# A change to a kernel

A Trainium2 kernel in raw Bass. Each change is traced through the code before it is run; then its result is given, and at the end why.

## The inputs

From the reference program:

~~~python
D_MODEL = 1024
BATCH = 1
SEQ = 512
DEPTH = 2
HEAD_DIM = 64
MEM_LEN = 256
NORM_EPS = 1e-6
Q_BLOCK = 128
NEG_INF = -1e30
FORCE_SCORE = 1e9
NSA_HEADS = 8
NSA_KV_HEADS = 2
NSA_GROUP = NSA_HEADS // NSA_KV_HEADS
NSA_CMP_LEN = 32
NSA_CMP_STRIDE = 16
NSA_SEL_LEN = 64
NSA_TOP_N = 8
NSA_WINDOW = 512
NSA_Q_BLOCK = 64
SWA_HEADS = 8
SWA_KV_HEADS = 2
SWA_GROUP = SWA_HEADS // SWA_KV_HEADS
SWA_WINDOW = 128
MLA_HEADS = 8
MLA_Q_RANK = 256
MLA_KV_RANK = 128
MLA_NOPE_DIM = 64
MLA_ROPE_DIM = 32
MLA_V_DIM = 64
ROPE_THETA = 10000.0
FOX_HEADS = 8
XA_HEADS = 4
N_BRANCH = 4
BRANCH_WIDTH = 512
D_FF = ((8 * D_MODEL + 3 * 256 - 1) // (3 * 256)) * 256
NSA_Q_COLS = NSA_HEADS * HEAD_DIM
NSA_KV_COLS = NSA_KV_HEADS * HEAD_DIM
SWA_Q_COLS = SWA_HEADS * HEAD_DIM
SWA_KV_COLS = SWA_KV_HEADS * HEAD_DIM
FOX_COLS = FOX_HEADS * HEAD_DIM
IN_COLS = sum(IN_SPLITS)
kernel_name = "hybrid_nsa_swa_mla_fox_gated_trunk"
~~~

The reference program's inputs, by name, type and shape:

~~~text
x: float32 [1, 512, 1024]
mem: float32 [1, 256, 1024]
positions: int32 [1, 512]
mix_norm_pre: float32 [2, 1024]
w_in: float32 [2, 1024, 4032]
nsa_cmp_w: float32 [2, 2, 32, 64, 64]
nsa_cmp_pe: float32 [2, 2, 32, 64]
swa_sinks: float32 [2, 8]
mla_q_norm: float32 [2, 256]
mla_w_q_up: float32 [2, 256, 768]
mla_kv_norm: float32 [2, 128]
mla_w_kv_up: float32 [2, 128, 1024]
fox_f_bias: float32 [2, 8]
w_branch: float32 [2, 4, 512, 1024]
w_gate: float32 [2, 4, 1024, 1024]
w_out: float32 [2, 1024, 1024]
mix_norm_post: float32 [2, 1024]
xa_norm_pre: float32 [2, 1024]
xa_mem_norm: float32 [2, 1024]
xa_w_q: float32 [2, 1024, 256]
xa_w_kv: float32 [2, 1024, 512]
xa_w_o: float32 [2, 256, 1024]
xa_norm_post: float32 [2, 1024]
ffn_norm_pre: float32 [2, 1024]
ffn_w_in: float32 [2, 1024, 5632]
ffn_w_out: float32 [2, 2816, 1024]
ffn_norm_post: float32 [2, 1024]
~~~

## The kernel

This version passes the check below. Parts that the changes do not touch are left out, as marked.

~~~python
import math
from contextlib import ExitStack
import concourse.bass as bass
import numpy as np
from concourse import mybir
from concourse.alu_op_type import AluOpType as ALU
F32 = mybir.dt.float32
F32R = mybir.dt.float32r
I32 = mybir.dt.int32
ACT = mybir.ActivationFunctionType
P = 128
S = 512
NT = S // P
D = 1024
KT = D // P
# ... lines 16 to 19 left out
HD = 64
H = 8
# ... lines 22 to 27 left out
ROT = 32
QR, KVR = 256, 128
BW = 512
# ... lines 31 to 34 left out
NO_SINK = 3e38
CREDIT = 2
RING = 4
_cols = np.cumsum([0, 512, 128, 128, 128, 128, 128, 128, 24, 512, 128, 128, 256, 128, 32, 512, 512, 512, 8]).tolist()
(C_NQ, C_NKC, C_NVC, C_NKS, C_NVS, C_NKW, C_NVW, C_NG, C_SQ, C_SK, C_SV,
# ... lines 40 to 45 stand in the diff
        out[name] = at
        at += n
    return out, at
UNITS = [("misc", 1), ("nsa", 10), ("gate0", 8), ("swa", 6), ("br0", 4), ("gate1", 8), ("mla", 3), ("br1", 4),
         ("qup", 2), ("kvup", 2), ("gate2", 8), ("br2", 4), ("fox", 12), ("gate3", 8), ("br3", 4), ("wout", 8),
         ("xq", 2), ("xkv", 4), ("xo", 2), ("ffin", 2 * FK), ("ffout", 3 * KT)]
UB, NU = offsets(UNITS)
CHUNKS = [("misc", 1), ("nsa", 10), ("cmp", 2), ("gate0", 8), ("swa", 6), ("br0", 8), ("gate1", 8), ("mla", 3),
          ("br1", 8), ("qup", 8), ("kvup", 8), ("gate2", 8), ("br2", 8), ("fox", 12), ("gate3", 8), ("br3", 8),
          ("wout", 8), ("xq", 2), ("xkv", 4), ("xo", 8), ("ffin", 2 * FK), ("ffout", KT)]
CB, NCH = offsets(CHUNKS)
PASSES = [("cmp", 8), ("sel", 8), ("win", 8), ("swa", 8), ("mla", 8), ("fox", 8), ("xa", XH)]
# ... lines 58 to 85 left out
RB, NRS = offsets(RESIDS)
# ... lines 87 to 91 left out
PJ_KV, PJ_N = 8, 16
# ... lines 93 to 101 left out
class Pass:
    def __init__(self, name, grouped=False, slopes=False, sink=False, gate=None, filler=(), heads=H):
        self.name, self.grouped, self.slopes, self.sink = name, grouped, slopes, sink
        self.gate, self.filler, self.heads = gate, filler, heads
# ... lines 106 to 116 left out
    def q_chunk(self, n):
        return SWA_AT[n] if self.name == "swa" else n
    def keys(self, i):
# ... lines 120 to 123 left out
        lo = max(i - 1, 0) if self.name == "swa" else 0
        return lo * P, (i + 1 - lo) * P
    def tiles(self, i):
        k0, w = self.keys(i)
        return (1, w) if w < P else (w // P, P)
    def slope(self, h):
# ... lines 130 to 136 stand in the diff
    def staged_at(self, n):
        span = self.steps // dict(ITEMS)[self.name]
        return 0 if n == 1 else span * (n - 1) + 1
def whole(name):
    return [(name, k) for k in range(dict(UNITS)[name])]
CMP = Pass("cmp", grouped=True, slopes=True, gate=0, filler=whole("gate0")[:5])
SEL = Pass("sel", grouped=True, slopes=True, gate=1, filler=whole("gate0")[5:] + whole("swa")[:2])
WIN = Pass("win", grouped=True, slopes=True, gate=2, filler=whole("swa")[2:])
SWA = Pass("swa", grouped=True, slopes=True, sink=True, filler=whole("gate1") + whole("mla"))
MLA = Pass("mla", filler=whole("gate2"))
FOX = Pass("fox", filler=whole("gate3"))
XA = Pass("xa", heads=XH)
def build(nc, x, mem, positions, mix_norm_pre, w_in, nsa_cmp_w, nsa_cmp_pe, swa_sinks, mla_q_norm, mla_w_q_up,
# ... lines 150 to 152 left out
    with ctx:
        def sb(name, shape, dt=F32, stack=ctx):
            return stack.enter_context(nc.sbuf_tensor(name, shape, dt))
        def sem(name):
            return ctx.enter_context(nc.semaphore(name))
# ... lines 158 to 164 left out
        ring = sb("ring", [P, RING, S])
        work, squares = ring[:, 0:2, :], ring[:, 2:4, :]
        ident = sb("ident", [P, P])
        ones = sb("ones", [P, P])
        dist = sb("dist", [P, (NT * (NT + 1) // 2) * P])
# ... lines 170 to 178 stand in the diff
        head_sink = sb("head_sink", [P, L * H, 2])
        head_now = sb("head_now", [P, H, 2])
        evac_scale = sb("evac_scale", [P, 2, 12])
        pick = sb("pick", [P, H], F32R)
        with ExitStack() as norms:
# ... lines 184 to 186 left out
        gate_tanh = sb("gate_tanh", [P, NT, 3 * H])
        coef = sb("coef", [P, 3, NT, H])
# ... lines 189 to 200 left out
        acc = [ctx.enter_context(nc.psum_tensor(f"acc{k}", [P, S], F32)) for k in range(2)]
# ... lines 202 to 204 left out
        with ExitStack() as st:
# ... lines 206 to 212 left out
            ang = sb("ang", [R_END, 3, S], stack=st)
            mem_ms = sb("mem_ms", [P, 3, MT], stack=st)
        with ExitStack() as st:
# ... lines 216 to 219 left out
            q_hi = sb("q_hi", [P, 2, S], F32R, st)
            q_lo = sb("q_lo", [P, 2, S], F32R, st)
            k_hi = sb("k_hi", [P, 2, S], F32R, st)
            k_lo = sb("k_lo", [P, 2, S], F32R, st)
# ... lines 224 to 227 left out
            with ExitStack() as mix:
                proj = sb("proj", [P, PJ_N, S], F32, mix)
# ... lines 230 to 239 left out
        block_in = [proj[:, c:c + 2, :].rearrange("p a b -> p (a b)").rearrange("p (l c) -> p l c", l=CMP_LEN)
                    for c in (14, 12)]
        m_f32 = wide_flat[:, 0:KT * M].rearrange("p (k m) -> p k m", k=KT)
        y_nsa = proj[:, 11:15, :]
        vc_feat = proj[:, 10, 0:NCP]
        logit, cum, exp_neg, softplus = (proj[0:H, 12 + n, :] for n in range(4))
        diag = squares[:, 0, :]
# ... lines 247 to 252 stand in the diff
        part_ready = sem("part_ready")
        acc_free = [sem(f"acc_free{k}") for k in range(2)]
        q_high = sem("q_high")
        qk_ready = sem("qk_ready")
        kg_high = sem("kg_high")
# ... lines 258 to 290 left out
        rope = sem("rope")
        rot_high = sem("rot_high")
# ... lines 293 to 309 left out
        s_far = sem("s_far")
        s_dist = sem("s_dist")
        s_masked = sem("s_masked")
        s_mem = sem("s_mem")
        s_mem_rstd = sem("s_mem_rstd")
# ... lines 315 to 320 stand in the diff
            w = ps.keys(i)[1]
            if ps is CMP:
                return dist_cmp[:, i, :]
            if ps is SWA:
# ... lines 325 to 327 left out
            if ps is XA:
# ... lines 329 to 332 left out
        def unit_at(l, u, j):
            return l * NU + 2 * j + u
# ... lines 335 to 340 left out
        def wait_chunk_read(eng, l, name, c):
            c += CB[name]
            wait_apart(eng, acc_free[c % 2], free_at(l, c, 1, 0) + 1)
        def wait_chunk(eng, l, name, k, j, n):
            q = SHAPE[name.rstrip("0123")][0]
            if n == q - 1:
                eng.wait_ge(w_used, unit_at(l, UB[name] + k, j) + 3)
            else:
                eng.wait_ge(part_ready, l * NPT + (2 * (q - 1)) * j + (PTB[name] + k * (q - 1) + n + 1))
        def units(eng, name, body, first=0, count=None):
            n = (dict(UNITS)[name] if count is None else count)
            if n // 2 > 1:
                with eng.Fori(0, n // 2) as j:
                    body(first, j)
                    body(first + 1, j)
            elif n // 2 == 1:
                body(first, 0)
# ... lines 358 to 365 stand in the diff
        block = ctx.enter_context(nc.Block())
        @block.sync
        def _(sp):
            sp.dma_start(x_tok, x[0].rearrange("(t p) d -> p t d", p=P)).then_inc(s_in, 16)
            sp.dma_start(mem_in[:, :, :], mem[0].rearrange("(t p) d -> p t d", p=P)).then_inc(s_in, 16)
            w_in_v = w_in.rearrange("l (k p) n -> l p k n", p=P)
            gate_v = w_gate.rearrange("l b (k p) n -> l b p k n", p=P)
            branch_v = w_branch.rearrange("l b (k p) n -> l b p k n", p=P)
            q_up_v = mla_w_q_up.rearrange("l (k p) n -> l p k n", p=P)
# ... lines 375 to 381 left out
            def slot(u, kts, cols):
                return w_f32[:, u % 2, 0:kts * cols].rearrange("p (k n) -> p k n", k=kts)
            def load(l, name, k, j, src, kts, cols):
                u = UB[name] + k
                sp.wait_ge(w_ready, unit_at(l, u, j) + 1)
                sp.dma_start(slot(u, kts, cols), src).then_inc(w_raw[u % 2], 16)
            sp.wait_ge(s_slot, 1)
            with sp.Fori(0, L) as l:
                u = UB["misc"]
                sp.wait_ge(w_ready, unit_at(l, u, 0) + 1)
                s3 = slot(u, KT, P)
                sp.dma_start(s3[:, :, R_R:R_END], w_in_v[l, :, :, C_MKR:C_FQ]).then_inc(w_raw[u % 2], 16)
# ... lines 394 to 399 stand in the diff
                    units(sp, name, body)
                def gate(b):
                    w_cols(gate_v[l, b], f"gate{b}", 0)
                def branch(b):
                    def body(k, j):
                        load(l, f"br{b}", k, j, branch_v[l, b, :, :, bass.ds(k * 256 + j * 512, 256)], BW // P, 256)
                    units(sp, f"br{b}", body)
                w_cols(w_in_v[l], "nsa", C_NQ)
                gate(0)
                w_cols(w_in_v[l], "swa", C_SQ)
                branch(0)
# ... lines 411 to 418 stand in the diff
                w_cols(w_in_v[l], "fox", C_FQ)
                gate(3)
                branch(3)
                w_cols(out_v[l], "wout", 0)
                w_cols(xq_v[l], "xq", 0)
                w_cols(xkv_v[l], "xkv", 0)
                units(sp, "xo", lambda k, j: load(l, "xo", k, j, xo_v[l, :, :, k * 512:(k + 1) * 512], 2, 512))
                units(sp, "ffin", lambda k, j: load(l, "ffin", k, j, ff_in_v[l, :, :, bass.ds(k * FF + j * P, P)],
                                                    KT, P))
                with sp.Fori(0, KT // 2) as c:
                    for half in range(2):
                        k0 = 0
                        for n, kts in enumerate(FF_UNITS):
                            load(l, "ffout", 3 * half + n, 3 * c,
                                 ff_out_v[l, :, k0:k0 + kts, bass.ds(c * (2 * P) + half * P, P)], kts, P)
                            k0 += kts
            for t in range(NT):
                sp.wait_ge(s_act, KT + 2 * (t + 1))
                sp.dma_start(out[0].rearrange("(t p) d -> p t d", p=P)[:, t, :], x_tok[:, t, :]).then_inc(s_out, 16)
            sp.wait_ge(s_out, 16 * NT)
        @block.gpsimd
        def _(pool):
            pool.sem_inc(summed, CREDIT)
            pool.memset(w_f32[:, 0, :], 0.0).then_inc(s_slot, 1)
            with nc.allow_non_contiguous_dma(reason="small inputs"):
# ... lines 444 to 456 left out
                pool.dma_start(head_sink[:, :, 1],
                               swa_sinks.rearrange("(o l) h -> o (l h)", o=1).to_broadcast([P, L * H])).then_inc(s_rows, 16)
# ... lines 459 to 475 left out
            pool.memset(evac_scale[:, 1, 0:4], -(HD ** -0.5)).then_inc(s_scale, 1)
            pool.wait_ge(s_scale, 1)
            for c in range(4):
                pool.memset(evac_scale[0:HD, 0, c:c + 1], -(HD ** -0.5) / CMP.slope(2 * c))
                pool.memset(evac_scale[HD:P, 0, c:c + 1], -(HD ** -0.5) / CMP.slope(2 * c + 1)).then_inc(s_scale, 1)
# ... lines 481 to 505 left out
            def power(l, name):
                for c in range(dict(NORMS)[name]):
                    sq = l * NSQ + (SQB[name] + c)
                    pool.wait_ge(squared, sq + 1)
                    if c == 0:
                        nc.gpsimd.tensor_tensor(square_sum[:, :], squares[:, 0, :], zero[:, 0:1].to_broadcast([P, S]),
                                                ALU.add).then_inc(summed, 1)
                    else:
                        pool.wait_ge(summed, sq + 2)
                        nc.gpsimd.tensor_tensor(square_sum[:, :], square_sum[:, :], squares[:, c % 2, :],
                                                ALU.add).then_inc(summed, 1)
# ... lines 517 to 543 left out
        def _(act):
            def split_high_part(l, u, j):
                act.wait_ge(w_raw[u % 2], raw_at(l, u, j))
                act.wait_ge(w_used, unit_at(l, u, j) + 1)
                nc.scalar.activation(w_hi[:, u % 2, :], w_f32[:, u % 2, :], ACT.Copy).then_inc(w_high, 1)
            def next_unit(l, name, k, j):
                split_high_part(l, UB[name] + k + 1, j)
            def evac(l, name, k, j, n, out_ap, in_ap=None, func=ACT.Copy, scale=1.0):
# ... lines 552 to 555 left out
                nc.scalar.activation(out_ap, src, func, scale=scale).then_inc(acc_free[c % 2], 1)
            def project(l, name, to, scale=1.0, table=None):
                q = SHAPE[name][0]
                def body(k, j):
                    next_unit(l, name, k, j)
                    for n in range(q):
                        by = scale if table is None else evac_scale[:, table, bass.ds(2 * j + k, 1)]
                        evac(l, name, k, j, n, to(k * q + n, 2 * q * j), scale=by)
                units(act, name, body)
            def square_chunk(l, name, c, src, scale=1.0):
# ... lines 566 to 569 left out
                nc.scalar.activation(squares[:, c % 2, :], src, ACT.Square, scale=scale).then_inc(squared, 1)
            def split_chunk(l, name, c, dst, src):
                act.wait_ge(split_in, l * NSI + (SIB[name] + c + 1))
                nc.scalar.activation(dst, src, ACT.Copy).then_inc(split_high, 1)
            def norm_split(l, name, before):
                act.wait_ge(w_used, unit_at(l, UB[before], 0) + 2)
                for c in range(KT):
                    split_chunk(l, name, c, h_hi[:, c, :], work[:, c % 2, :])
            def turn_high_part(l, name, n, k, dst, src):
                t = l * NTN + n + (TB[name] + k)
                act.wait_ge(turned, t + 3)
                nc.scalar.activation(dst, src, ACT.Copy).then_inc(turn_high, 1)
# ... lines 582 to 586 left out
            def attend(l, ps, values, key_chunk=None):
# ... lines 588 to 590 left out
                buf = proj_x if ps is XA else proj
                keys = {"cmp": NCP, "xa": M}.get(ps.name, S)
                def copy_filler(n):
# ... lines 594 to 596 left out
                    elif name == "swa":
                        evac(l, name, k, 0, 0, proj[:, SWA_AT[k], :], scale=evac_scale[:, 0, k:k + 1])
                    else:
                        evac(l, name, k, 0, 0, wide[:, k, :], func=ACT.Tanh, scale=0.5)
                def split_group_keys():
                    if ps is CMP:
                        wait_chunk_read(act, l, "cmp", 0)
                    act.wait_ge(scored, st + 4 * NT)
                    for kv in range(KVH):
                        for half in range(2):
                            src = kg32[:, kv, :] if ps is CMP else proj[kv * HD:(kv + 1) * HD, key_chunk, :]
                            ins = nc.scalar.activation(k_hi[half * HD:(half + 1) * HD, kv, 0:keys], src, ACT.Copy)
                    ins.then_inc(kg_high, 1)
                def stage(n):
# ... lines 611 to 617 stand in the diff
                        nc.scalar.activation(q_hi[:, n % 2, :], buf[:, ps.q_chunk(n), :], ACT.Copy).then_inc(q_high, 1)
                def probabilities(s):
                    h, i = divmod(s, NT)
                    w = ps.keys(i)[1]
                    act.wait_ge(biased, st + (s + 3))
# ... lines 623 to 625 left out
                    nc.scalar.activation(ring[:, s % RING, 0:w], ring[:, s % RING, 0:w], ACT.Exp,
                                         bias=neg_max[:, s % 4:s % 4 + 1], scale=-1.0,
                                         accum_out=row_sum[:, s % 4:s % 4 + 1]).then_inc(exped, 1)
                def high(s):
                    n, rows = ps.tiles(s % NT)
# ... lines 631 to 633 left out
                def out_high_part(h):
                    if ps is WIN:
                        if h % 2:
                            act.wait_ge(head_done, l * NHD + (HB[ps.name] + h + 3))
                            nc.scalar.activation(y_hi[:, h // 2, :], y_nsa[:, h // 2, :], ACT.Copy).then_inc(out_high, 1)
                    elif ps.gate is None:
                        act.wait_ge(applied, st + (4 * h + 6))
                        nc.scalar.activation(y_hi[h % 2 * HD:(h % 2 + 1) * HD, h // 2, :], o_acc[h % 2][0:HD, :],
                                             ACT.Copy).then_inc(out_high, 1)
# ... lines 643 to 648 left out
                for s in range(ps.steps + 6):
# ... lines 650 to 656 left out
                    for n, (name, k) in enumerate(ps.filler):
                        if ps.copied_at(n) == s:
                            copy_filler(n)
                        if ps.split_at(n) == s:
                            next_unit(l, name, k, 0)
                    late = 8 if ps is WIN else 6
# ... lines 663 to 669 stand in the diff
                square_chunk(l, nm, c, acc[ch % 2][:, :], scale)
                nc.scalar.activation(wide[:, c, :], acc[ch % 2][:, :], ACT.Copy, scale=scale).then_inc(acc_free[ch % 2], 1)
            for c in range(KT):
                act.wait_ge(s_pe, c + 2)
# ... lines 674 to 683 stand in the diff
                    act.wait_ge(s_act, KT)
                    square_chunk(l, "mix_pre", c, trunk[:, c, :])
                norm_split(l, "mix_pre", "misc")
                next_unit(l, "misc", 0, 0)
                evac(l, "misc", 0, 0, 0, narrow[:, :])
                project(l, "nsa", lambda c, r_: proj[:, bass.ds(r_ + c, 1), :], table=0)
                act.wait_ge(ng_turned, l + 1)
                act.wait_ge(s_act, KT)
                nc.scalar.activation(gate_tanh[:, :, :], SUMS[:, 0:NT * 3 * H].rearrange("p (t g) -> p t g", t=NT),
                                     ACT.Tanh, scale=0.5).then_inc(ng_tanh, 1)
# ... lines 694 to 697 left out
                attend(l, SWA, ("v_swa", 1, P, NT), PJ_K["swa"])
                branch(l, 1)
                wait_chunk_read(act, l, "mla", 1)
                wait_chunk_read(act, l, "mla", 2)
                for c in range(2):
                    square_chunk(l, "mlaq", c, proj[:, LATENT_AT[c], :])
                for c in range(2):
# ... lines 705 to 715 stand in the diff
                act.wait_ge(forget, l * 9 + 2)
                nc.scalar.activation(exp_neg, logit, ACT.Exp, scale=-1.0).then_inc(forget_act, 1)
                act.wait_ge(forget_act, l * 2 + 1)
                nc.scalar.activation(softplus, exp_neg, ACT.Ln, bias=1.0).then_inc(forget_act, 1)
                attend(l, FOX, ("v_fox", 4, P, NT))
                branch(l, 3)
                act.wait_ge(w_used, unit_at(l, UB["wout"], 0) + 2)
                for c in range(KT):
                    act.wait_ge(merged, l * NMG + (NMG - KT + c + 1))
                    nc.scalar.activation(h_hi[:, c, :], trunk[:, c, :], ACT.Copy).then_inc(split_high, 1)
                for c in range(KT):
                    next_unit(l, "wout", c, 0)
# ... lines 728 to 748 left out
                def ff(j, last=False):
# ... lines 750 to 753 left out
                    nc.scalar.activation(work[:, 0, :], acc[c % 2][:, :], ACT.Tanh, scale=0.5).then_inc(ff_tanh, 1)
                    next_unit(l, "ffin", 1, j)
                    act.wait_ge(acc_free[(c + 1) % 2], free_at(l, c + 1, 1, j) + 1)
                    nc.scalar.activation(a_hi[:, bass.ds(j, 1), :], work[:, 0, :], ACT.Copy).then_inc(split_high, 1)
                with act.Fori(0, FK) as j:
                    ff(j)
                for c in range(KT):
# ... lines 761 to 764 left out
                    act.wait_ge(w_used, unit_at(l, UB["ffout"] + 3 * c + 2, 0) + 3)
                    square_chunk(l, "ffn_post", c, acc[ch % 2][:, :])
                    nc.scalar.activation(wide[:, c, :], acc[ch % 2][:, :], ACT.Copy).then_inc(acc_free[ch % 2], 1)
            for n in range(2 * NT):
                act.wait_ge(s_pe, KT + 1 + n + 1)
                nc.scalar.activation(x_tok[:, n // 2, (n % 2) * S:(n % 2 + 1) * S], turn[n % 2][:, :],
                                     ACT.Copy).then_inc(s_act, 1)
        @block.tensor
        def _(pe):
# ... lines 774 to 778 left out
            def product(dst, lhs, rhs, n, count, last_sem=None, added=0):
# ... lines 780 to 782 left out
                if last_sem is not None and n == count - 1:
# ... lines 784 to 788 left out
            def unit_terms(l, name, k, j, n0, n1, rhs, free=S):
# ... lines 790 to 792 left out
                for n in range(n0, n1):
                    m, r = divmod(n, per)
                    c = CB[name] + k * q + m
                    if n == 0:
                        pe.wait_ge(w_ready, unit_at(l, u, j) + 3)
                    if r == 0:
                        pe.wait_ge(acc_free[c % 2], free_at(l, c, q, j))
                    cols = P if name == "misc" else q * width
# ... lines 801 to 831 left out
            def attend(l, ps, values):
# ... lines 833 to 838 left out
                def score(s):
                    h, i = divmod(s, NT)
                    k0, w = ps.keys(i)
                    item, slot, rows = ps.item(h)
# ... lines 843 to 888 left out
            def branch(l, b):
                if b == 0:
                    wait_apart(pe, nsa_out, l * 4 + 4)
                else:
                    wait_apart(pe, head_done, l * NHD + (HB[("swa", "mla", "fox")[b - 1]] + H + 2))
                units(pe, f"br{b}", lambda k, j: whole_unit(l, f"br{b}", k, j, y_rhs))
            def when_split(l, name, rhs):
                waited = set()
                def of_chunk(kt):
                    if kt not in waited:
                        pe.wait_ge(split_ready, l * NSP + (SPB[name] + kt + 1))
                    waited.add(kt)
                    return rhs(kt)
                return of_chunk
            def project(l, name, rhs=h_rhs, free=S, after=None):
                count = dict(UNITS)[name]
                if after is None:
                    units(pe, name, lambda k, j: whole_unit(l, name, k, j, rhs, free))
                    return
                whole_unit(l, name, 0, 0, when_split(l, after, rhs), free)
                if count > 1:
                    whole_unit(l, name, 1, 0, rhs, free)
                if count > 2:
                    with pe.Fori(0, count // 2 - 1) as j:
                        whole_unit(l, name, 2, j, rhs, free)
                        whole_unit(l, name, 3, j, rhs, free)
# ... lines 915 to 943 left out
            with pe.Fori(0, L) as l:
# ... lines 945 to 947 left out
                wait_chunk_read(pe, l, "misc", 0)
# ... lines 949 to 953 left out
                for cv in range(2):
# ... lines 955 to 959 left out
                    pe.wait_ge(acc_free[c % 2], free_at(l, c, 1, 0))
# ... lines 961 to 995 left out
                wait_chunk_read(pe, l, "kvup", 7)
# ... lines 997 to 999 left out
                wait_chunk_read(pe, l, "fox", 11)
# ... lines 1001 to 1020 left out
                for c in range(KT):
                    ch = CB["ffout"] + c
                    n = kt0 = 0
                    pe.wait_ge(acc_free[ch % 2], free_at(l, ch, 1, 0))
                    for k, kts in enumerate(FF_UNITS):
                        u = UB["ffout"] + 3 * c + k
                        pe.wait_ge(w_ready, unit_at(l, u, 0) + 3)
                        for kt in range(kts):
                            if c == 0:
                                pe.wait_ge(split_ready, l * NSP + (SPB["ffa"] + kt0 + kt + 1))
# ... lines 1031 to 1038 left out
            for n in range(2 * NT):
                t, half = divmod(n, 2)
# ... lines 1041 to 1047 left out
        def _(dve):
            dve.sem_inc(w_ready, CREDIT)
            dve.sem_inc(trunk_new, 1)
            dve.sem_inc(rope, 1)
            dve.sem_inc(acc_free[0], 1)
            dve.sem_inc(acc_free[1], 1)
# ... lines 1054 to 1056 left out
            def split_rest(l, u, j):
                dve.wait_ge(w_high, unit_at(l, u, j) + 1)
                nc.vector.tensor_tensor(w_lo[:, u % 2, :], w_f32[:, u % 2, :], w_hi[:, u % 2, :].bitcast(F32),
                                        ALU.subtract).then_inc(w_ready, 1)
            def next_unit(l, name, k, j):
                split_rest(l, UB[name] + k + 1, j)
            def gain(l, name, c):
                return gains[:, bass.ds(l * NG + (GB[name] + c), 1)]
            def rstd_rows(l, name, width):
                n = dict(NORMS)[name]
                dve.wait_ge(token_sums, l * NNORM + NB_OF[name] + 1)
                nc.vector.tensor_scalar(mean_sq[:, :], SUMS[:, 0:NT], 1.0 / width, EPS, ALU.mult,
                                        ALU.add).then_inc(ms_ready, 1)
                dve.wait_ge(rstd_ready, l * NNORM + NB_OF[name] + 1)
                nc.vector.tensor_tensor(diag.rearrange("p (t c) -> p t c", t=NT),
                                        ident[:, :].unsqueeze(1).to_broadcast([P, NT, P]),
                                        rstd[:, :].unsqueeze(2).to_broadcast([P, NT, P]), ALU.mult).then_inc(diag_ready, 1)
# ... lines 1074 to 1077 left out
            def norm(l, name, width, src, hi, lo):
                n = dict(NORMS)[name]
                rstd_rows(l, name, width)
                for c in range(n + 1):
                    if c < n:
                        if c > 1:
                            dve.wait_ge(split_ready, l * NSP + (SPB[name] + c - 1))
                        nc.vector.scalar_tensor_tensor(work[:, c % 2, :], src(c), gain(l, name, c), RBC[:, :], ALU.mult,
                                                       ALU.mult).then_inc(split_in, 1)
# ... lines 1087 to 1090 left out
            def add_to_trunk(l, name, phase):
                rstd_rows(l, name, D)
                wait_chunk_read(dve, l, phase, KT - 1)
                for c in range(KT + 1):
                    at = l * NRS + (RB[name] + c)
                    if c < KT:
                        if c > 1:
                            dve.wait_ge(trunk_new, at)
                        nc.vector.scalar_tensor_tensor(work[:, c % 2, :], wide[:, c, :], gain(l, name, c), RBC[:, :],
                                                       ALU.mult, ALU.mult).then_inc(scaled_out, 1)
                    if c > 0:
                        dve.wait_ge(scaled_out, at)
                        nc.vector.tensor_tensor(trunk[:, c - 1, :], trunk[:, c - 1, :], work[:, (c - 1) % 2, :],
                                                ALU.add).then_inc(trunk_new, 1)
# ... lines 1105 to 1108 left out
            def value_turns(l, name, count, rows, tiles):
                for n in range(count):
                    bank = turn[(TB[name] + n) % 2][0:rows, 0:tiles * P].rearrange("p (t f) -> p t f", t=tiles)
                    at = (slice(0, rows), slice(0, tiles), slice(n * P, (n + 1) * P))
                    turn_rest(l, name, 0, n, v_lo[at], bank, v_hi[at])
            def attend(l, ps, values, key_chunk=None):
                st = l * (4 * NHD) + 4 * HB[ps.name]
                items = dict(ITEMS)[ps.name]
                buf = proj_x if ps is XA else proj
                keys = {"cmp": NCP, "xa": M}.get(ps.name, S)
                def split_group_keys():
                    dve.wait_ge(kg_high, l * NKG + (KGB[ps.name] + 1))
                    own = [slice(0, HD) if ps is CMP else slice(kv * HD, (kv + 1) * HD) for kv in range(KVH)]
                    for kv in range(KVH):
                        src = kg32[:, kv, :] if ps is CMP else proj[own[kv], key_chunk, :]
                        ins = nc.vector.tensor_tensor(k_lo[own[kv], kv, 0:keys], src,
                                                      k_hi[own[kv], kv, 0:keys].bitcast(F32), ALU.subtract)
                    ins.then_inc(kg_low, 1)
                    dve.wait_ge(kg_low, l * NKG + (KGB[ps.name] + 1))
                    for kv in range(KVH):
                        other = slice(HD, P) if own[kv].start == 0 else slice(0, HD)
                        nc.vector.tensor_copy(k_lo[other, kv, 0:keys], k_lo[own[kv], kv, 0:keys].bitcast(F32))
                def stage(n):
                    dve.wait_ge(q_high, l * NIT + (IB[ps.name] + n + 1))
                    if ps is MLA:
                        nc.vector.tensor_tensor(k_lo[0:HD, n % 2, :], proj[0:HD, PJ_KV + n, :],
                                                k_hi[0:HD, n % 2, :].bitcast(F32), ALU.subtract)
# ... lines 1136 to 1143 stand in the diff
                    w = ps.keys(i)[1]
                    dve.wait_ge(turned, l * NTN + (TB[ps.name] + max(s - RING + CREDIT, 0) + 1))
                    due = dve.to_reg(st + (4 * NT + s + 1))
                    dve.wait_ge(s_masked, 3 * NT)
                    dve.wait_ge(scored, due)
                    nc.vector.tensor_tensor_reduce(
                        ring[:, s % RING, 0:w], scores[s % 2][:, 0:w], bias(ps, i), ps.slope(h),
                        head_now[:, h, 0:1] if ps.sink else NO_SINK, ALU.add, ALU.min,
                        neg_max[:, s % 4:s % 4 + 1]).then_inc(biased, 1)
                def divide(s):
                    h, i = divmod(s, NT)
                    c = slice(s % 4, s % 4 + 1)
                    dve.wait_ge(exped, st + (s + 1))
                    total = row_sum[:, c]
                    if ps.sink:
                        total = whole_sum[:, c]
                        nc.vector.tensor_tensor(total, row_sum[:, c], sink_exp[:, c], ALU.add).then_inc(sink_added, 1)
# ... lines 1161 to 1166 left out
                    if ps.gate is None:
                        nc.vector.tensor_scalar(p, p, over_sum[:, c], None, ALU.mult).then_inc(divided, 1)
                    else:
                        nc.vector.tensor_scalar(p, p, over_sum[:, c], coef[:, ps.gate, i, h:h + 1], ALU.mult,
                                                ALU.mult).then_inc(divided, 1)
                def out(h):
                    rows = slice(h % 2 * HD, (h % 2 + 1) * HD)
# ... lines 1174 to 1183 left out
                    else:
                        nc.vector.tensor_tensor(dst, src, dst, ALU.add).then_inc(head_done, 1)
                def nsa_rest(c):
                    dve.wait_ge(out_high, l * NOUT + (OB["nsa"] + c + 1))
# ... lines 1188 to 1196 left out
                for s in range(ps.steps + 6):
# ... lines 1198 to 1201 left out
                    if 2 <= s <= ps.steps + 1:
                        t = s - 2
                        n, rows = ps.tiles(t % NT)
# ... lines 1205 to 1216 left out
            def branch(l, b):
                def body(k, j):
                    next_unit(l, f"br{b}", k, j)
                    for n in range(2):
                        c = CB[f"br{b}"] + 2 * k + n
                        i = 4 * j + 2 * k + n
                        wait_chunk(dve, l, f"br{b}", k, j, n)
# ... lines 1224 to 1226 left out
                        else:
                            dst = work[:, n, :]
                        nc.vector.scalar_tensor_tensor(dst, wide[:, bass.ds(i, 1), :], 1.0, acc[c % 2][:, :], ALU.add,
                                                       ALU.mult).then_inc(acc_free[c % 2], 1)
                        if b > 0:
                            dve.wait_ge(acc_free[c % 2], free_at(l, c, 2, j) + 1)
                            m = trunk[:, bass.ds(i, 1), :]
                            nc.vector.tensor_tensor(m, m, dst, ALU.add).then_inc(merged, 1)
# ... lines 1235 to 1251 stand in the diff
            nc.vector.tensor_copy(gains[:, :], turn[0][:, 0:L * NG]).then_inc(s_dve, 1)
            nc.vector.tensor_copy(cmp_pe[:, :], turn[0][:, P:P + L * 2 * CMP_LEN]).then_inc(s_dve, 1)
            dve.wait_ge(s_angle, 1)
            r = slice(R_R, R_END)
            nc.vector.tensor_copy(ang[r, 0, :], scores[0][r, :]).then_inc(s_dve, 1)
            dve.wait_ge(s_const, 7)
            nc.vector.tensor_scalar(head_sink[:, :, 0], head_sink[:, :, 1], -1.0, None, ALU.mult)
            for b in range(0, P, 32):
                nc.vector.tensor_copy(pick[b:b + H, :], ident[b:b + H, b:b + H])
            for i in range(NT):
# ... lines 1262 to 1268 left out
                nc.vector.scalar_tensor_tensor(far, far, -1.0, far, ALU.mult, ALU.max).then_inc(s_dist, 1)
                dve.wait_ge(s_far, 2 * i + 2)
                nc.vector.scalar_tensor_tensor(far_cmp, far_cmp, -1.0, far_cmp, ALU.mult, ALU.max).then_inc(s_dist, 1)
# ... lines 1272 to 1279 left out
            nc.vector.tensor_scalar(mem_ms[:, 1, :], mem_ms[:, 0, :], 1.0 / D, EPS, ALU.mult, ALU.add).then_inc(s_mem, 1)
            dve.wait_ge(s_mem_rstd, 1)
            for t in range(MT):
                nc.vector.tensor_scalar(mem_in[:, t, :], mem_in[:, t, :], mem_ms[:, 2, t:t + 1], None,
                                        ALU.mult).then_inc(s_mem, 1)
# ... lines 1285 to 1289 left out
            for many in (4096.0, 1.0):
                dve.wait_ge(s_dve, n)
                nc.vector.tensor_scalar(t, a, 1.0 / (TWO_PI * many), MAGIC, ALU.mult, ALU.add).then_inc(s_dve, 1)
# ... lines 1293 to 1295 left out
                for part in two_pi_parts():
                    dve.wait_ge(s_dve, n)
                    nc.vector.scalar_tensor_tensor(a, t, -part * many, a, ALU.mult, ALU.add).then_inc(s_dve, 1)
# ... lines 1299 to 1302 left out
            nc.vector.scalar_tensor_tensor(t, a, -1.0, a, ALU.mult, ALU.max).then_inc(s_dve, 1)
            dve.wait_ge(s_dve, n + 2)
            nc.vector.tensor_scalar(t, t, -1.0, math.pi / 2, ALU.mult, ALU.add).then_inc(s_reduced, 1)
            with dve.Fori(0, L) as l:
                split_rest(l, 0, 0)
                h_norm(l, "mix_pre")
# ... lines 1309 to 1315 stand in the diff
                for cv in range(2):
                    src = proj[:, PJ_K["cmp"] + cv, :]
                    for n in range(2):
                        nc.vector.tensor_copy(block_in[cv][:, n * CMP_STRIDE:(n + 1) * CMP_STRIDE, 0:NC],
                                              src[:, n * CMP_STRIDE:n * CMP_STRIDE + NC * CMP_STRIDE].rearrange(
# ... lines 1321 to 1323 left out
                for cv in range(2):
                    c = CB["cmp"] + cv
                    dve.wait_ge(part_ready, l * NPT + (cv + 1))
                    if cv == 0:
# ... lines 1328 to 1331 left out
                        ins.then_inc(acc_free[c % 2], 1)
                    else:
                        nc.vector.tensor_scalar(vc_feat[:, 0:NC], acc[c % 2][:, 0:NC], acc[c % 2][:, NC:NCP], None,
                                                ALU.add).then_inc(acc_free[c % 2], 1)
                dve.wait_ge(ng_tanh, l + 1)
                for h in range(3):
                    ins = nc.vector.tensor_scalar(coef[:, h, :, :], gate_tanh[:, :, h:3 * H:3], 0.5, 0.5, ALU.mult, ALU.add)
                ins.then_inc(ng_coef, 1)
                dve.wait_ge(ng_coef, l * 2 + 1)
                nc.vector.tensor_tensor(coef[:, 0, :, :], coef[:, 0, :, :],
                                        row_sees[:, :].unsqueeze(2).to_broadcast([P, NT, H]), ALU.mult).then_inc(ng_coef, 1)
# ... lines 1343 to 1345 left out
                branch(l, 0)
                attend(l, SWA, ("v_swa", 1, P, NT), PJ_K["swa"])
                dve.sem_inc(sink_added, 4 * (NHD - HB["mla"]))
                branch(l, 1)
# ... lines 1350 to 1364 stand in the diff
                project(l, "fox")
                at = l * 9
                nc.vector.tensor_scalar(cum, narrow[R_F:R_F + H, :], f_bias[:, bass.ds(l, 1)], None,
                                        ALU.add).then_inc(forget, 1)
                dve.wait_ge(forget, at + 1)
                nc.vector.scalar_tensor_tensor(logit, cum, -1.0, cum, ALU.mult, ALU.max).then_inc(forget, 1)
                dve.wait_ge(forget, at + 2)
# ... lines 1372 to 1374 left out
                dve.wait_ge(forget, at + 4)
                nc.vector.tensor_tensor(logit, cum, softplus, ALU.subtract).then_inc(forget, 1)
                dve.wait_ge(forget, at + 5)
                nc.vector.tensor_tensor_scan(cum, logit, logit, 0.0, ALU.add, ALU.bypass).then_inc(forget, 1)
                dve.wait_ge(forget, at + 6)
                for b in range(0, P, 2 * 32):
                    nc.vector.tensor_copy(cum_rows[b:b + H, :], cum).then_inc(forget, 1)
                dve.wait_ge(forget, at + 8)
# ... lines 1383 to 1395 left out
                for c in range(KT + 1):
                    if c < KT:
                        dve.wait_ge(split_ready, l * NSP + (SPB["mem"] + c - 1))
                        nc.vector.tensor_scalar(work[:, c % 2, 0:M], m_f32[:, c, :], gain(l, "mem", c), None,
                                                ALU.mult).then_inc(split_in, 1)
# ... lines 1401 to 1409 left out
                def ff(j):
# ... lines 1411 to 1413 left out
                    nc.vector.scalar_tensor_tensor(work[:, 0, :], work[:, 0, :], 1.0, acc[c % 2][:, :], ALU.add,
                                                   ALU.mult).then_inc(acc_free[c % 2], 1)
                    next_unit(l, "ffin", 1, j)
                    wait_chunk(dve, l, "ffin", 1, j, 0)
                    dve.wait_ge(acc_free[c % 2], free_at(l, c, 1, j) + 1)
                    nc.vector.scalar_tensor_tensor(work[:, 0, :], work[:, 0, :], 0.5, acc[(c + 1) % 2][:, :], ALU.mult,
                                                   ALU.mult).then_inc(acc_free[(c + 1) % 2], 1)
# ... lines 1421 to 1446 left out
~~~

## The check

Each version is built for the chip and then run in the instruction-level simulator with its race detector on. The run must end, and the outputs must be finite and agree with the reference within bounds. A version can fail by a data race, a semaphore race, a deadlock, NaN or inf, wrong values, a read of memory that it has not written, or a refusal by the build. The simulator fills memory that was never written with NaN and refuses most reads of bytes that still belong to an earlier tile. The race detector takes semaphore waits and drains, with what follows from them, as order. Queue order serves between TensorE's matmuls and transposes, except in the row-tile case below; on another engine it does not order a compute instruction's write after an earlier compute instruction's read, whatever the distance. It also counts as data races, when nothing orders them, two engines on one PSUM bank and 32-partition quadrant, reads included; two matmuls from different row tiles of one tiling mode into one bank and quadrant; and two Pool instructions in which different Q7 cores both read or both write the same 16 partitions, the cores being counted from each operand's start partition. A wait on an engine's compute instruction covers its earlier compute instructions. Most reads of SBUF or PSUM bytes last written under another tensor's name are refused, padding included.

## Change 1, to the kernel above

~~~diff
--- before.py
+++ after.py
@@ -40,6 +40,7 @@
  C_MQ, C_MKV, C_MKR, C_FQ, C_FK, C_FV, C_FF, IN_COLS) = _cols
 R_F, R_G, R_R = 0, 32, 64
 R_END = R_R + ROT
+TURNED = slice(R_R, P)
 def offsets(parts):
     at, out = 0, {}
     for name, n in parts:
@@ -130,7 +131,7 @@
         return 2.0 ** -(h + 1) if self.slopes else 1.0
     def item(self, h):
         if self.name == "mla":
-            return h, h % 2, slice(0, HD + ROT)
+            return h, h % 2, slice(0, P)
         return h // 2, (h // 2) % 2, slice(h % 2 * HD, (h % 2 + 1) * HD)
     def key_slot(self, h):
         return h // (H // KVH) if self.grouped else self.item(h)[1]
@@ -170,9 +171,8 @@
         dist_swa = sb("dist_swa", [P, NT, 2 * P])
         dist_cmp = sb("dist_cmp", [P, NT, NCP])
         mask = sb("mask", [P, S])
-        cos = sb("cos", [R_END, S])
-        sin = sb("sin", [R_END, S])
-        narrow = sb("narrow", [R_END, S])
+        cos_sin = sb("cos_sin", [P, S])
+        narrow = sb("narrow", [P, S])
         gains = sb("gains", [P, L * NG])
         cmp_pe = sb("cmp_pe", [P, L * 2 * CMP_LEN])
         f_bias = sb("f_bias", [H, L])
@@ -247,6 +247,7 @@
         SUMS, RBC = scores[0], scores[1]
         w_raw = [sem(f"w_raw{k}") for k in range(2)]
         misc_raw = sem("misc_raw")
+        turned_raw = [sem(f"turned_raw{k}") for k in range(2)]
         w_high = sem("w_high")
         w_ready = sem("w_ready")
         w_used = sem("w_used")
@@ -315,6 +316,7 @@
         s_mem_turned = sem("s_mem_turned")
         s_mem_out = sem("s_mem_out")
         s_out = sem("s_out")
+        s_table = sem("s_table")
         def off(i):
             return i * (i + 1) // 2 * P
         def bias(ps, i):
@@ -358,8 +360,8 @@
                 body(first + 1, 0)
             if n % 2:
                 body(first + n - 1, 0)
-        SHAPE = {"misc": (1, KT, R_END), "nsa": (1, KT, P), "swa": (1, KT, P), "mla": (1, KT, P), "fox": (1, KT, P),
-                 "gate": (1, KT, P), "br": (2, BW // P, P), "qup": (4, QR // P, HD + ROT), "kvup": (4, KVR // P, P),
+        SHAPE = {"misc": (1, KT, P), "nsa": (1, KT, P), "swa": (1, KT, P), "mla": (1, KT, P), "fox": (1, KT, P),
+                 "gate": (1, KT, P), "br": (2, BW // P, P), "qup": (4, QR // P, P), "kvup": (4, KVR // P, P),
                  "wout": (1, KT, P), "xq": (1, KT, P), "xkv": (1, KT, P), "xo": (4, XH * HD // P, P),
                  "ffin": (1, KT, P)}
         FF_UNITS = [8, 8, FK - 16]
@@ -394,6 +396,8 @@
                 with nc.allow_non_contiguous_dma(reason="narrow projections"):
                     sp.dma_start(s3[:, :, R_F:R_F + H], w_in_v[l, :, :, C_FF:IN_COLS]).then_inc(misc_raw, 16)
                     sp.dma_start(s3[:, :, R_G:R_G + 3 * H], w_in_v[l, :, :, C_NG:C_SQ]).then_inc(misc_raw, 16)
+                    for to, c in ((R_END, C_MKR + ROT // 2), (R_END + ROT // 2, C_MKR)):
+                        sp.dma_start(s3[:, :, to:to + ROT // 2], w_in_v[l, :, :, c:c + ROT // 2]).then_inc(misc_raw, 16)
                 def w_cols(view, name, c0):
                     def body(k, j):
                         load(l, name, k, j, view[:, :, bass.ds(c0 + k * P + j * (2 * P), P)], KT, P)
@@ -411,8 +415,19 @@
                 gate(1)
                 w_cols(w_in_v[l], "mla", C_MQ)
                 branch(1)
-                w = 4 * (HD + ROT)
-                units(sp, "qup", lambda k, j: load(l, "qup", k, j, q_up_v[l, :, :, k * w:(k + 1) * w], QR // P, w))
+                for k in range(2):
+                    u = UB["qup"] + k
+                    sp.wait_ge(w_ready, unit_at(l, u, 0) + 1)
+                    heads = slot(u, QR // P, 4 * P).rearrange("p k (h c) -> p k h c", h=4)
+                    cols = q_up_v[l, :, :, k * 4 * (HD + ROT):(k + 1) * 4 * (HD + ROT)].rearrange(
+                        "p k (h c) -> p k h c", h=4)
+                    with nc.allow_non_contiguous_dma(reason="rotary halves, exchanged"):
+                        for kt in range(QR // P):
+                            for to, c in ((HD + ROT, HD + ROT // 2), (HD + 3 * ROT // 2, HD)):
+                                sp.dma_start(heads[:, kt, :, to:to + ROT // 2],
+                                             cols[:, kt, :, c:c + ROT // 2]).then_inc(turned_raw[k], 16)
+                        sp.dma_start(heads[:, 0, :, 0:HD + ROT], cols[:, 0, :, :]).then_inc(turned_raw[k], 16)
+                        sp.dma_start(heads[:, 1, :, 0:HD + ROT], cols[:, 1, :, :]).then_inc(w_raw[u % 2], 16)
                 units(sp, "kvup", lambda k, j: load(l, "kvup", k, j, kv_up_v[l, :, :, k * 512:(k + 1) * 512], 1, 512))
                 gate(2)
                 branch(2)
@@ -611,7 +626,7 @@
                     act.wait_ge(scored, st + (4 * NT + span * (n - 1)))
                     if ps is MLA:
                         nc.scalar.activation(k_hi[0:HD, n % 2, :], proj[0:HD, PJ_KV + n, :], ACT.Copy)
-                        nc.scalar.activation(q_hi[0:HD + ROT, n % 2, :], proj[0:HD + ROT, n, :], ACT.Copy).then_inc(q_high, 1)
+                        nc.scalar.activation(q_hi[:, n % 2, :], proj[:, n, :], ACT.Copy).then_inc(q_high, 1)
                     else:
                         if not ps.grouped:
                             nc.scalar.activation(k_hi[:, n % 2, 0:keys], buf[:, PJ_K[ps.name] + n, 0:keys], ACT.Copy)
@@ -663,7 +678,13 @@
                     if s >= late and (s - late) % 4 == 0 and (s - late) // 4 < ps.heads:
                         out_high_part((s - late) // 4)
             def branch(l, b):
-                units(act, f"br{b}", lambda k, j: next_unit(l, f"br{b}", k, j))
+                if b == 1:
+                    for k in range(4):
+                        if k == 3:
+                            act.wait_ge(turned_raw[0], l * 80 + 80)
+                        next_unit(l, "br1", k, 0)
+                else:
+                    units(act, f"br{b}", lambda k, j: next_unit(l, f"br{b}", k, j))
             def out_chunk(l, name, k, j, n, scale, nm, c):
                 ch = CB[name] + c
                 wait_chunk(act, l, name, k, j, n)
@@ -674,10 +695,10 @@
                 nc.scalar.activation(trunk[:, c, :], turn[(c + 1) % 2][:, :], ACT.Copy).then_inc(s_act, 1)
             act.wait_ge(s_reduced, 1)
             r = slice(R_R, R_END)
-            nc.scalar.activation(sin[r, :], ang[r, 0, :], ACT.Sin)
-            nc.scalar.activation(cos[r, :], ang[r, 1, :], ACT.Sin)
+            nc.scalar.activation(cos_sin[R_END:P, :], ang[r, 0, :], ACT.Sin)
+            nc.scalar.activation(cos_sin[r, :], ang[r, 1, :], ACT.Sin).then_inc(s_table, 1)
             with act.Fori(0, L) as l:
-                act.wait_ge(misc_raw, l * 32 + 32)
+                act.wait_ge(misc_raw, l * 64 + 64)
                 split_high_part(l, 0, 0)
                 for c in range(KT):
                     act.wait_ge(trunk_new, l * NRS + 1)
@@ -705,11 +726,19 @@
                     split_chunk(l, "mlaq", c, y_hi[:, c, :], work[:, c % 2, :])
                 square_chunk(l, "mlakv", 0, proj[:, LATENT_AT[2], :])
                 split_chunk(l, "mlakv", 0, y_hi[:, 2, :], work[:, 0, :])
-                project(l, "qup", lambda c, r_: proj[0:HD + ROT, c, :], scale=-(HD + ROT) ** -0.5)
+                for k in range(2):
+                    if k == 0:
+                        act.wait_ge(turned_raw[1], l * 80 + 80)
+                    next_unit(l, "qup", k, 0)
+                    for n in range(4):
+                        c = 4 * k + n
+                        act.wait_ge(rope, l * 12 + (6 + c))
+                        nc.scalar.activation(proj[0:HD, c, :], acc[(CB["qup"] + c) % 2][0:HD, :], ACT.Copy,
+                                             scale=-(HD + ROT) ** -0.5).then_inc(acc_free[(CB["qup"] + c) % 2], 1)
                 project(l, "kvup", lambda c, r_: proj[:, PJ_KV + c, :])
-                act.wait_ge(rope, l * 36 + 37)
+                act.wait_ge(rope, l * 12 + 5)
                 for e in range(2):
-                    nc.scalar.activation(k_hi[HD:HD + ROT, e, :], narrow[R_R:R_END, :], ACT.Copy).then_inc(rot_high, 1)
+                    nc.scalar.activation(k_hi[HD:P, e, :], narrow[TURNED, :], ACT.Copy).then_inc(rot_high, 1)
                 attend(l, MLA, ("v_mla", 4, P, NT))
                 branch(l, 2)
                 project(l, "fox", lambda c, r_: proj[:, bass.ds(r_ + c, 1), :], table=1)
@@ -1136,8 +1165,7 @@
                     elif not ps.grouped:
                         nc.vector.tensor_tensor(k_lo[:, n % 2, 0:keys], buf[:, PJ_K[ps.name] + n, 0:keys],
                                                 k_hi[:, n % 2, 0:keys].bitcast(F32), ALU.subtract)
-                    rows = slice(0, HD + ROT if ps is MLA else P)
-                    nc.vector.tensor_tensor(q_lo[rows, n % 2, :], buf[rows, ps.q_chunk(n), :], q_hi[rows, n % 2, :].bitcast(F32),
+                    nc.vector.tensor_tensor(q_lo[:, n % 2, :], buf[:, ps.q_chunk(n), :], q_hi[:, n % 2, :].bitcast(F32),
                                             ALU.subtract).then_inc(qk_ready, 1)
                 def bias_scores(s):
                     h, i = divmod(s, NT)
@@ -1235,17 +1263,28 @@
                 units(dve, f"br{b}", body)
             def project(l, name):
                 units(dve, name, lambda k, j: next_unit(l, name, k, j))
-            def rotate(l, n, rows_of):
-                at = l * 36 + (4 * n + 1)
-                r = slice(R_R, R_END)
-                half = ROT // 2
+            def rotate_key(l):
+                at = l * 12 + 1
+                dve.wait_ge(s_table, 1)
                 wait_apart(dve, rope, at)
-                nc.vector.stream_shuffle(work[r, 0, :], rows_of, list(range(half, ROT)) + list(range(half))).then_inc(rope, 1)
-                nc.vector.tensor_tensor(work[r, 1, :], rows_of, cos[r, :], ALU.mult).then_inc(rope, 1)
+                nc.vector.tensor_tensor(work[TURNED, 0, :], narrow[TURNED, :], cos_sin[TURNED, :],
+                                        ALU.mult).then_inc(rope, 1)
                 dve.wait_ge(rope, at + 1)
-                nc.vector.tensor_tensor(work[r, 0, :], work[r, 0, :], sin[r, :], ALU.mult).then_inc(rope, 1)
+                nc.vector.tensor_copy(work[R_R:R_END, 1, :], work[R_END:P, 0, :]).then_inc(rope, 1)
+                dve.wait_ge(rope, at + 2)
+                nc.vector.tensor_tensor(narrow[R_R:R_END, :], work[R_R:R_END, 0, :], work[R_R:R_END, 1, :],
+                                        ALU.add).then_inc(rope, 1)
                 dve.wait_ge(rope, at + 3)
-                nc.vector.tensor_tensor(rows_of, work[r, 0, :], work[r, 1, :], ALU.add).then_inc(rope, 1)
+                nc.vector.tensor_copy(narrow[R_END:P, :], narrow[R_R:R_END, :]).then_inc(rope, 1)
+            def rotated_queries(l):
+                for k in range(2):
+                    next_unit(l, "qup", k, 0)
+                    for n in range(4):
+                        c = 4 * k + n
+                        wait_chunk(dve, l, "qup", k, 0, n)
+                        nc.vector.scalar_tensor_tensor(proj[TURNED, c, :], acc[(CB["qup"] + c) % 2][TURNED, :],
+                                                       -(HD + ROT) ** -0.5, cos_sin[TURNED, :], ALU.mult,
+                                                       ALU.mult).then_inc(rope, 1)
             dve.wait_ge(s_rows, 16 * (2 * len(GAINS) + KVH + 4))
             nc.vector.tensor_copy(pos_row[:, :], pos_int[:, :]).then_inc(s_dve, 1)
             dve.wait_ge(s_pe, 1)
@@ -1309,7 +1348,7 @@
                 project(l, "misc")
                 project(l, "nsa")
                 wait_chunk_read(dve, l, "misc", 0)
-                rotate(l, 0, narrow[r, :])
+                rotate_key(l)
                 nc.vector.memset(kg32[:, :, NC:NCP], 0.0)
                 nc.vector.memset(vc_feat[:, NC:NCP], 0.0)
                 wait_chunk_read(dve, l, "nsa", 9)
@@ -1350,15 +1389,11 @@
                 wait_chunk_read(dve, l, "mla", 2)
                 norm(l, "mlaq", QR, lambda c: proj[:, LATENT_AT[c], :], lambda c: y_hi[:, c, :], lambda c: y_lo[:, c, :])
                 norm(l, "mlakv", KVR, lambda c: proj[:, LATENT_AT[2], :], lambda c: y_hi[:, 2, :], lambda c: y_lo[:, 2, :])
-                project(l, "qup")
+                rotated_queries(l)
                 project(l, "kvup")
-                wait_chunk_read(dve, l, "qup", 7)
-                for h in range(H):
-                    rotate(l, 1 + h, proj[r, h, :])
                 for e in range(2):
                     dve.wait_ge(rot_high, l * 2 + (e + 1))
-                    dve.wait_ge(rope, l * 36 + 37)
-                    nc.vector.tensor_tensor(k_lo[HD:HD + ROT, e, :], narrow[r, :], k_hi[HD:HD + ROT, e, :].bitcast(F32),
+                    nc.vector.tensor_tensor(k_lo[HD:P, e, :], narrow[TURNED, :], k_hi[HD:P, e, :].bitcast(F32),
                                             ALU.subtract)
                 attend(l, MLA, ("v_mla", 4, P, NT))
                 branch(l, 2)
~~~

### Trace

1. Hunks, in order.
- `TURNED = slice(64, 128)` is added.
- The MLA `item` rows become 0..127.
- `cos` and `sin` merge into `cos_sin [P, S]`, and `narrow` grows to P rows.
- Semaphores `turned_raw[0..1]` and `s_table` are added.
- `SHAPE` widths of misc and qup become 128.
- SP adds two misc DMAs on `misc_raw`, and replaces each qup load by six DMAs.
- ACT `stage` copies all 128 query rows.
- ACT `branch(1)` is unrolled with a `turned_raw[0]` wait.
- The Sin table goes to `cos_sin`, and the `misc_raw` wait becomes 64 per layer.
- ACT qup evacuation covers rows 0..63 after `rope`, and the `k_hi` rotary copy covers 64..127.
- DVE `q_lo` is full height, `rotate` gives way to `rotate_key` and `rotated_queries`, and `k_lo` covers 64..127.

2. Is the new algebra the old rotation? The old code formed `rows[(i+16)%32]*sin[i] + rows[i]*cos[i]`. The new misc columns 96..111 take `C_MKR+16..`, and 112..127 take `C_MKR..`, which is the same exchange. `cos_sin[96+i]` is the old `sin[i]`, since its source is `ang[r, 0, :]`. For queries, rows 64..95 hold q*cos and rows 96..127 hold exchanged q*sin. The key holds its rotated value twice. The 128-row product is then (q*cos + exchanged q*sin)·k_rot, the old score. The scale `-(HD + ROT) ** -0.5` is on both halves of the query. The values agree.

3. Are all qup weight bytes written? `slot(u, 2, 512)` has 1024 columns, the size xo already uses. Per kt and head, 0..95 comes from the main DMA. In `((96, 80), (112, 64))`, columns 96..111 and 112..127 are filled 16 at a time. Both kt values are covered and no two DMAs overlap. Each side is [128, 4, n] with a contiguous last dimension, so no partition is stepped outside dim 0. With width 128, `cols = q * width` is 512, matching the slot's k stride.

4. DMA counts. misc: two old plus two new on `misc_raw` give 64, and the wait is `l * 64 + 64`. qup: four halves plus one main give five times 16, and the waits are `l * 80 + 80`; the sixth DMA goes to `w_raw`, one increment per unit as before. Can a partial count pass? Each wait asks for the total. The next layer's DMAs wait `w_ready`, which follows ACT's split of this layer's unit through `w_high`, so they cannot fill this count. The Trainium skill's DMA page warns that two DMAs sharing a semaphore confuse intermediate counts; none is waited on here.

5. Is the right unit guarded? br1 has four units and qup follows it in `UNITS`. ACT `branch(1)` at k=3 splits `UB["br1"]+4 = UB["qup"]`, right after the `turned_raw[0]` wait. In the qup loop k=0 splits qup unit 1 after `turned_raw[1]`, and k=1 splits kvup 0. The unrolled k=0..3 with j=0 gives the same `unit_at` values as 2*j+k did.

6. `rope` arithmetic. The initial `dve.sem_inc(rope, 1)` remains. `rotate_key` adds 4 and the queries add 8, so 12 per layer. Layer 0: entry 1, key products 2, 3, 4, 5, then query c brings it to 6+c, ending at 13. Layer 1 enters at `12+1`. ACT waits `12l+6+c` for chunk c: 6 at c=0, 10 at c=4, 13 at c=7. The key wait is `12l+5`. Only DVE increments it, so no other increment can meet a wait.

7. `rotate_key` hazards. The product writes work slot 0 rows 64..127; the copy reads 96..127 after `at+1`; the add reads both slots after `at+2` and overwrites `narrow` 64..95, which the product read; the last copy follows `at+3`. Every read-after-write and write-after-read pair has a wait between. Could the product overwrite `work` while the norm's subtracts still read it? `wait_chunk_read(dve, l, "misc", 0)` waits for ACT's evacuation, which follows the misc matmuls; the unprinted part of PE's misc call carries their split waits, and the old rotation wrote `work` at this same point. Later writes of `work` are behind the wait at `at+3`, which covers the add, its last reader here.

8. Table readiness. The first Sin writes `cos_sin[96:128]` from partitions 64..95 and the second writes 64..95 and increments `s_table`. A wait on it covers the earlier ACT instruction. DVE waits `s_table` 1 before the first read, and no read names rows 0..63. Dropping one 2 KiB buffer leaves space smaller than before.

9. PSUM during qup. Chunk 0: DVE waits `wait_chunk`, reads acc rows 64..127, increments `rope`; ACT then reads rows 0..63 of that bank and increments `acc_free`. PE may write chunk 2 in the bank only after `acc_free`, which follows both reads. Chunks 4 and 7 run alike, and n==3 uses `w_used`. While ACT reads chunk c, DVE reads c+1 in the other bank. One `acc_free` increment per chunk is kept. No two engines meet in one bank and quadrant.

10. Can the new ACT-behind-DVE order lock up? At k=0 both do `next_unit` first, ACT raising `w_high`, DVE raising `w_ready`. DVE then needs PE only; ACT needs DVE. At k=1 ACT's kvup split needs PE finished with qup 0; chunks 2 and 3 needed frees of 0 and 1, already given by ACT in k=0. SP's qup loads stand before anything dependent on them. No cycle appears.

11. DVE now writes `proj[64:128, c]`, formerly ACT's. Could earlier readers of those chunks still run? PE's qup matmul is behind the `mlaq` norm's split results and behind all SWA matmuls in its queue, and `wait_chunk` waits on PE. ACT's SWA staging was awaited through `q_high`. ACT's write to rows 0..63 follows through `rope`.

12. Removed waits: `wait_chunk_read(dve, l, "qup", 7)` and `rope` 37. DVE's `k_lo` subtract waits `rot_high`, which ACT raises after waiting `rope` at `12l+5` and after its qup evacuations, so `narrow[96:128]` and its duplicate are visible. MLA `q_hi` reads rows 64..127 after ACT's `rope` 12l+13, and `q_lo` follows `q_high`. Both `k_hi` and `k_lo` rows 64..127 exist for both slots, and rows 0..63 come from `stage`.

13. Operand rules. The paired SBUF inputs of the rotary steps all start at 64: narrow with cos_sin, work with work, narrow with k_hi. The query instruction has one PSUM input. The shifts 96→64 and 64→96 move 32 partitions in single-input copies. The vector engine page's different-quadrant hazard is not met.

14. The source expression of `evac` and PE's reads of `narrow` are left out. `evac` served both 96- and 128-row outputs before, consistent with a width from `SHAPE`; nothing printed contradicts 128 rows.

15. Forecast: a pass. The riskiest access is ACT's and DVE's shared reading of the qup bank, closed by `act.wait_ge(rope, l * 12 + (6 + c))` ahead of the `acc_free` increment. What risk remains lies in the unprinted lines that use the old 96-row width.

Verdict before the run: it passes the check (chance of passing: 86 in 100).

### Result

The version passed the check.

## Why change 1 passed

A near version failed with a semaphore race:

~~~text
SemaphoreRace: SP (I-354) increments semaphore 103:turned_raw from 80 to 96 and is not ordered after Activation (I-3008)'s wait for it >= 80, which can be met by SP (I-323) (incremented it to 16), SP (I-328) (incremented it to 32), SP (I-333) (incremented it to 48), SP (I-338) (incremented it to 64), SP (I-341) (incremented it to 80) and also by SP (I-328) (incremented it to 32), SP (I-333) (incremented it to 48), SP (I-338) (incremented it to 64), SP (I-341) (incremented it to 80) and this update: on hardware the wait may pass after either.
~~~

From that version to this one:

~~~diff
--- before.py
+++ after.py
@@ -248,5 +248,5 @@
         w_raw = [sem(f"w_raw{k}") for k in range(2)]
         misc_raw = sem("misc_raw")
-        turned_raw = sem("turned_raw")
+        turned_raw = [sem(f"turned_raw{k}") for k in range(2)]
         w_high = sem("w_high")
         w_ready = sem("w_ready")
@@ -426,6 +426,6 @@
                             for to, c in ((HD + ROT, HD + ROT // 2), (HD + 3 * ROT // 2, HD)):
                                 sp.dma_start(heads[:, kt, :, to:to + ROT // 2],
-                                             cols[:, kt, :, c:c + ROT // 2]).then_inc(turned_raw, 16)
-                        sp.dma_start(heads[:, 0, :, 0:HD + ROT], cols[:, 0, :, :]).then_inc(turned_raw, 16)
+                                             cols[:, kt, :, c:c + ROT // 2]).then_inc(turned_raw[k], 16)
+                        sp.dma_start(heads[:, 0, :, 0:HD + ROT], cols[:, 0, :, :]).then_inc(turned_raw[k], 16)
                         sp.dma_start(heads[:, 1, :, 0:HD + ROT], cols[:, 1, :, :]).then_inc(w_raw[u % 2], 16)
                 units(sp, "kvup", lambda k, j: load(l, "kvup", k, j, kv_up_v[l, :, :, k * 512:(k + 1) * 512], 1, 512))
@@ -682,5 +682,5 @@
                     for k in range(4):
                         if k == 3:
-                            act.wait_ge(turned_raw, l * 160 + 80)
+                            act.wait_ge(turned_raw[0], l * 80 + 80)
                         next_unit(l, "br1", k, 0)
                 else:
@@ -729,5 +729,5 @@
                 for k in range(2):
                     if k == 0:
-                        act.wait_ge(turned_raw, l * 160 + 160)
+                        act.wait_ge(turned_raw[1], l * 80 + 80)
                     next_unit(l, "qup", k, 0)
                     for n in range(4):
~~~

The easiest place to break is the count that releases the split of qup unit 0. Each qup unit posts five increments of 16, four rotary halves and one main DMA, so 80; the sixth DMA goes to `w_raw[u % 2]`.

In the near version both units raised one `turned_raw`, and ACT waited for `l * 160 + 80`. SP's unit 1 loads wait only for `unit_at(l, u, 0) + 1` on `w_ready`. With `CREDIT = 2` that is met once br1's last unit is split, so unit 1's DMAs can be in flight while unit 0's still are. The message shows this: I-323 to I-341 raise the count to 80, and I-354, likely unit 1's first half, takes it from 80 to 96 unordered with the wait in I-3008. Its increments could stand in for a missing unit 0 increment.

The deciding rule comes from the message; the DMA page says likewise, one semaphore per in-flight slot. The lines that hold are `turned_raw = [sem(f"turned_raw{k}") for k in range(2)]` and `then_inc(turned_raw[k], 16)`: each semaphore has exactly five increments a layer and a wait for all of them, `l * 80 + 80`. The next layer's loads into a unit wait on `w_ready`, behind ACT's split through `w_high`. A chip run: not run.

The trace in hindsight. The forecast was right. Step 11 is loose: in the old qup, ACT wrote only rows 0..95 of each query chunk and DVE's `rotate` rewrote 64..95, so rows 64..127 were not all ACT's. Step 4 decided it: five times 16 is 80, each wait asks for the whole total, and the next layer's DMAs follow the split. It did not spell out that unit 1's DMAs may be in flight with unit 0's, which is why one shared `turned_raw` could not serve the wait for `l * 160 + 80`. Step 15 called the shared reading of the qup bank the riskiest access; the near run points to `turned_raw` instead. Steps 7 and 14 rested on left-out lines, the misc call's split waits and the source in `evac`; the pass settles both in the simulator only.

To carry over. When one load is divided into several DMAs that count on a semaphore, check whether the next slot's DMAs can be issued before the wait on the first slot's total; if so, and if their increments are not ordered after the first slot's increments either, a wait for the first slot's total alone needs a semaphore that the next slot's DMAs do not raise.
